# A change to a kernel

A Trainium2 kernel in raw Bass. Each change is traced through the code before it is run; then its result is given, and at the end why.

## The inputs

From the reference program:

~~~python
D_MODEL = 1024
BATCH = 1
SEQ = 256
DEPTH = 1
D_MIX = D_MODEL
D_A = D_MIX // 2
D_B = D_MIX - D_A
HEAD_CH = 64
N_HEADS_A = D_A // HEAD_CH
N_HEADS_B = D_B // HEAD_CH
CONV_A_WIDTH = 3
CONV_B_WIDTH = 31
D_IN = 3 * D_A + 2 * D_B
N_GROUPS = 4
EXPERTS_PER_GROUP = 8
N_EXPERTS = N_GROUPS * EXPERTS_PER_GROUP
TOP_K_IN_GROUP = 2
D_EXPERT = D_MODEL // 2
EPS = 1e-6
DEPTH_2 = 2
CHUNK = 64
HEAD_DIM = 64
H_A = 8
LEFT_CHUNKS = 8
REL_MAX = 256
H_B = 4
H_C = 8
H_IDX = 4
D_IDX = 64
TOPK_MAX = 256
H_X = 4
MEM_LEN = 256
D_FF = -(-8 * D_MODEL // (3 * 256)) * 256
QB = 128
ROPE_THETA = 10000.0
W_A = H_A * HEAD_DIM
W_B = H_B * 2 * HEAD_DIM
W_C = H_C * HEAD_DIM
IN_SPLITS = (W_A, W_A, W_A, W_B, W_B, W_B, W_C, W_C, W_C, H_IDX * D_IDX, D_IDX, H_IDX, 3 * D_MODEL)
N_IN = 3 * W_A + 3 * W_B + 3 * W_C + H_IDX * D_IDX + D_IDX + H_IDX + 3 * D_MODEL
REL_TABLE = CHUNK + REL_MAX
_drawn_inputs = setup_inputs
def setup_inputs(seed=0):
    out = dict(first_inputs(seed))
    for name, value in second_inputs(seed + 1).items():
        if name != "x":
            out[name + "_2"] = value
    return out
def setup_inputs(seed=0):
    import zlib
    import numpy as np
    out = dict(_drawn_inputs(seed))
    spreads = {}
    factors = {'b_route_group': 8.0, 'b_route_expert': 3.048, 'norm_cross_2': 6.014, 'mem_norm_2': 4.153}
    for name, (base, spread) in spreads.items():
        noise = np.random.default_rng([zlib.crc32(name.encode()), seed]).standard_normal(out[name].shape)
        drawn = base * np.exp(spread * noise) if base else spread * noise
        out[name] = __import__('jax').numpy.asarray(drawn.astype(out[name].dtype))
    for name, factor in factors.items():
        out[name] = (out[name] * factor).astype(out[name].dtype)
    return out
~~~

## The kernel

This version passes the check below. Parts that the changes do not touch are left out, as marked.

~~~python
from contextlib import ExitStack
import numpy as np
import concourse.bass as bass
from concourse import mybir
F32 = mybir.dt.float32
F32R = mybir.dt.float32r
I32 = mybir.dt.int32
ALU = mybir.AluOpType
ACT = mybir.ActivationFunctionType
AX = mybir.AxisListType
P = 128
SEQ = 256
D = 1024
KD = D // P
TT = SEQ // P
HALF = 512
D_A = 512
CH = 64
TAPS_A, TAPS_B = 3, 31
PAD_A, PAD_B = 1, 15
EPS = 1e-6
N_GROUPS, PER_GROUP = 4, 8
N_EXPERTS = N_GROUPS * PER_GROUP
PAIRS = N_EXPERTS // 2
D_EXPERT = 512
SLOTS = 64
MAX_PASSES = SEQ // SLOTS
LAYERS = 2
CHUNK = 64
REL = 320
REL_ROW = CHUNK + REL
TOPK = min(256, SEQ // 4)
D_FF = 2816
KF = D_FF // P
SCALE = float(CH) ** -0.5
NEG = -1.0e30
LAYER_LINKS = 124
TAKEN = -3.0e38
RING = 6
RAW = 3
PARTS = 4
PIECE = 4096
DUOS = 4
DUO = 1024
CONST = {}
# ... lines 46 to 51 left out
N_CONST = _at
# ... lines 53 to 68 left out
MIX_PIECES = [("w_in", c) for c in (3, 4, 0, 2, 1)] + [("w_out", 0), ("w_out", 1)]
MIX_SLOTS = [0, 1, 2, 3, 4, 5, 4]
Q_A, K_A, V_A, Q_B, K_B, V_B, Q_C, K_C, V_C = (("in", 512 * i, 512) for i in range(9))
IDX = ("in", 4608, 324)
GATES = [("in", 4932 + 512 * i, 512) for i in range(6)]
DOWN = [(0, 3), (3, 6), (6, 9), (9, 12), (12, 15), (15, 18), (18, 22)]
LAYER_PIECES = ([Q_A, K_A, V_A, Q_B, K_B, V_B, IDX] + GATES[:2] + [Q_C, K_C, V_C] + GATES[2:]
                + [("up", b) for b in range(3)] + [("out", 0), ("out", 1), ("kv_x",), ("q_x",), ("o_x",)]
                + [("gu", i) for i in range(KF // 2)] + [("down", i) for i in range(len(DOWN))])
N_MIX, N_LAYER = len(MIX_PIECES), len(LAYER_PIECES)
assert N_LAYER % RAW == 0
def is_split(piece):
    return piece[0] in ("out", "gu", "down") or (piece[0] == "in" and piece[2] == HALF)
def chunks_of(piece):
    if not is_split(piece):
        return 0
    return DOWN[piece[1]][1] - DOWN[piece[1]][0] if piece[0] == "down" else 4
SPLIT_THROUGH = [sum(chunks_of(p) for p in LAYER_PIECES[:i + 1]) for i in range(N_LAYER)]
DIRECT_THROUGH = [sum(not is_split(p) for p in LAYER_PIECES[:i + 1]) for i in range(N_LAYER)]
N_CHUNKS, N_DIRECT = SPLIT_THROUGH[-1], DIRECT_THROUGH[-1]
LAST_CHUNKS = N_CHUNKS - SPLIT_THROUGH[N_LAYER - RAW - 1]
LOADS = [2 if p[0] == "gu" else 1 for p in LAYER_PIECES]
EARLY = (["x0", "x1", "n_mix"] + [f"win{i}" for i in range(5)] + ["mem0", "mem1", "n_mem"]
         + ["ln_mean", "ln_var", "heads0", "heads1", "wout0", "wout1", "n_ffn", "tok0", "tok1", "logits", "rank"])
LATE = ["n_final"]
LAST = ["n_last", "out0", "out1"]
UNITS = ([("A", c, t) for c in range(4) for t in range(TT)] + [("B", c, t) for c in range(4) for t in range(TT)]
         + [("C", c, t) for c in range(4) for t in range(TT)] + [("X", c, t) for c in range(2) for t in range(TT)])
N_UNITS = len(UNITS)
ROPES = ["qb", "kb", "idx", "qc", "kc"]
# ... lines 99 to 111 left out
def gate_parts(starts, piece, gate):
    return {s + o: [("gates", piece + i, gate + i, o)] for i, s in enumerate(starts) for o in range(4)}
WORK = ([("norm", "mix"), ("lam",), ("proj", 0, "qa"), ("proj", 1, "ka"), ("proj_v", 2, "va"),
# ... lines 115 to 173 left out
WORK_SPLIT = with_splits(WORK)
POOL_CHUNKS = range(SPLIT_THROUGH[8], SPLIT_THROUGH[11])
def low_parts(n, on_pool):
    return sum((j in POOL_CHUNKS) == on_pool for j in range(n + 1))
NORM_OF = {0: "mix", 19: None, 24: "ffn"}
# ... lines 179 to 184 left out
        elif kind in ("proj", "proj_v"):
# ... lines 186 to 213 left out
def seat(names, before, at):
    units = others = 0
    for name in names:
        assert name not in at, name
        if name.startswith("u_"):
            d, units = units % 3, units + 1
        elif name.startswith("g_"):
            d = 3
        else:
            d, others = others % DUOS, others + 1
        at[name] = (d, before[d])
        before[d] += 1
def build(nc, x, mem, cst, vec1, vec2, relpad, w_in, w_out, w1, w3, w2, w_in_2, w_up_a, w_up_b, w_up_c,
# ... lines 227 to 235 left out
    with ExitStack() as ctx:
        def sb(name, shape, dt=F32):
            return ctx.enter_context(nc.sbuf_tensor(name, shape, dt))
        def sem(name):
            return ctx.enter_context(nc.semaphore(name))
        psum = ctx.enter_context(nc.psum_tensor("psum", [P, DUOS, DUO], F32))
        with ExitStack() as first_block:
            ring = first_block.enter_context(nc.sbuf_tensor("ring", [P, RING, PIECE], F32))
# ... lines 244 to 258 left out
        with ExitStack() as feed_forward:
            act_parts = feed_forward.enter_context(nc.sbuf_tensor("act_parts", [P, 2, 24, SEQ], F32R))
        act_hi, act_lo = act_parts[:, 0], act_parts[:, 1]
        big = sb("big", [P, 24 * SEQ])
        qk = sb("qk", [P, 16 * SEQ])
        vals = sb("vals", [P, 2, TT, HALF])
        outs = sb("outs", [P, 3, 4, SEQ])
# ... lines 266 to 277 left out
        def c(name):
            a, b = CONST[name]
            return consts[:, a:b]
        def g1(name):
            a, b = VEC1[name]
            return v1[:, a:b]
        def g2(name):
            a, b = VEC2[name]
            return v2[:, a:b]
        ident = c("ident")
# ... lines 288 to 292 left out
        tok_mix, tok_cross, tok_last = rtok[:, 4:6], rtok[:, 6:8], rtok[:, 8:10]
        def view(t, at, *dims):
            n = int(np.prod(dims))
            ap = t[:, at:at + n]
            if len(dims) == 2:
                return ap.rearrange("p (a b) -> p a b", a=dims[0])
            if len(dims) == 3:
                return ap.rearrange("p (a b c) -> p a b c", a=dims[0], b=dims[1])
            return ap
# ... lines 302 to 308 left out
        yT = view(big, 0, KD, SEQ)
        mem_std = score[:]
        root_heads = view(big, 4096, KD, SEQ)
        htok = view(big, 0, TT, D)
        sel = view(big, 2048, TT, 2, SLOTS)
        selw = view(big, 2048 + 256, TT, 2, SLOTS)
        xs = view(big, 2048 + 512, KD, P)
        selwT = view(big, 2048 + 512 + 1024, SEQ)
        silu1 = view(big, 3840 + 256, D_EXPERT)
        hid = view(big, 3840 + 768, D_EXPERT)
        hidT = view(big, 3840 + 1280, 4, P)
        ysb = view(qk, 0, D)
        gates = view(big, 0, 24, SEQ)
        heads = {n: view(qk, 4 * SEQ * i, 4, SEQ) for i, n in enumerate(("qa", "ka", "qb", "kb"))}
# ... lines 323 to 333 left out
        def small(*dims):
            n = int(np.prod(dims))
            at = used[0]
            used[0] += n
            assert used[0] <= 1024
            return view(route, at, *dims) if len(dims) > 1 else route[:, at:at + n]
        G, E = N_GROUPS, PER_GROUP
# ... lines 341 to 353 left out
        rank = small(TT, N_EXPERTS)
# ... lines 355 to 360 left out
        (ident_in, up_half, consts_in, mem_in, squares_a, x_in, vec2_in, turned, sq_ready, sums_done, std_ready, h_ready, x_ready,
         dve_chain, pad_ready, conv_a_ready, yb_raw, centred, silu_b, y_ready,
         logits_done, gexp_ready, gneg_ready, d12_ready, e12_ready, member_ready, ranks_done, passes_ready,
         sel_ready, gathered, xs_ready, selwT_ready, w1_done, w3_done, silu1_ready, hid_ready, hidT_done, hidT_ready,
         w2_done, ysb_ready, scat_done, scat_added, moe_chain,
         lam_dot, lam_exp, rot_done, cos_ready, rope_ready, idx_raw, idx_done, relu_ready, selneg_ready,
         scores_done, rowmax_ready, exp_ready, probs_ready, probsT_done, probsT_ready, attn_done, subln_ready,
# ... lines 368 to 370 left out
         act_ready, tanh_in) = (sem(n) for n in (
            "ident_in up_half consts_in mem_in squares_a x_in vec2_in turned sq_ready sums_done std_ready h_ready x_ready "
            "dve_chain pad_ready conv_a_ready yb_raw centred silu_b y_ready "
            "logits_done gexp_ready gneg_ready d12_ready e12_ready member_ready ranks_done passes_ready "
            "sel_ready gathered xs_ready selwT_ready w1_done w3_done silu1_ready hid_ready hidT_done hidT_ready "
            "w2_done ysb_ready scat_done scat_added moe_chain "
            "lam_dot lam_exp rot_done cos_ready rope_ready idx_raw idx_done relu_ready selneg_ready "
            "scores_done rowmax_ready exp_ready probs_ready probsT_done probsT_ready attn_done subln_ready "
# ... lines 379 to 382 left out
        def duo(name):
            return psum[:, seats[name][0], :]
        def enter(eng, name, l=0):
            d, n = seats[name]
            eng.wait_ge(duo_free[d], l * layer_tenancies[d] + n + 1)
        def freed(eng, name, l=0):
            d, n = seats[name]
            eng.wait_ge(duo_free[d], l * layer_tenancies[d] + n + 2)
        def free_of(name):
            return duo_free[seats[name][0]]
        def slot_of(i):
            return ring[:, MIX_SLOTS[i], :]
        def done_piece(eng, i):
            eng.wait_ge(piece_done, i + 1)
        def arrived(eng, i):
            eng.wait_ge(ring_full[MIX_SLOTS[i]], MIX_SLOTS[:i + 1].count(MIX_SLOTS[i]) * 16)
        def raw_of(i):
            return raw[:, i % RAW, :]
        def raw_arrived(eng, i, l):
            so_far = sum(LOADS[j] for j in range(i % RAW, i + 1, RAW))
            a_layer = sum(LOADS[j] for j in range(i % RAW, N_LAYER, RAW))
            eng.wait_ge(raw_full[i % RAW], (l * a_layer + so_far) * 16)
        def product_done(eng, i, l):
            if is_split(LAYER_PIECES[i]):
                eng.wait_ge(chunk_used, l * N_CHUNKS + SPLIT_THROUGH[i] + PARTS)
            else:
                eng.wait_ge(direct_done, l * N_DIRECT + DIRECT_THROUGH[i])
        def parts_ready(eng, n, l, before=0):
            if n in POOL_CHUNKS:
                eng.wait_ge(w_lo_pool_ready, l * len(POOL_CHUNKS) + low_parts(n, True))
            else:
                eng.wait_ge(w_lo_ready, (l - before) * (N_CHUNKS - len(POOL_CHUNKS)) + low_parts(n, False) + LAST_CHUNKS)
        def low_part(eng, n, l):
            eng.wait_ge(w_hi_ready, l * N_CHUNKS + n + 1)
            if eng is nc.gpsimd:
                eng.sem_inc(held, 1)
            return eng.tensor_tensor(chunk_part(w_lo, n), chunk_raw(n), chunk_part(w_hi, n).bitcast(F32), ALU.subtract)
        def raw_free(eng, i, l):
            before = (i - RAW) % N_LAYER
            if is_split(LAYER_PIECES[before]):
                parts_ready(eng, SPLIT_THROUGH[before] - 1, l, int(i < RAW))
            else:
                assert i >= RAW
                eng.wait_ge(direct_done, l * N_DIRECT + DIRECT_THROUGH[before])
        def chunk_source(n):
            i = next(j for j in range(N_LAYER) if SPLIT_THROUGH[j] > n)
            return i, n - (SPLIT_THROUGH[i] - chunks_of(LAYER_PIECES[i]))
        def chunk_raw(n):
            i, o = chunk_source(n)
            if LAYER_PIECES[i][0] == "down":
                return view(raw_of(i), o * D, KD, P)
            whole = view(raw_of(i), 0, KD, HALF)
            return whole[:, 2 * o:2 * o + 2, :] if is_values(i) else whole[:, :, o * P:(o + 1) * P]
        def is_values(i):
            return LAYER_PIECES[i] in (V_A, V_B, V_C)
        def buffer_user(n):
            if n >= PARTS:
                return n - PARTS
            return next(j for j in range(N_CHUNKS - PARTS, N_CHUNKS) if j % PARTS == n) - N_CHUNKS
        def chunk_part(parts, n):
            i, _ = chunk_source(n)
            dims = (2, HALF) if is_values(i) else (KD, P)
            return view(parts[:, n % PARTS, :], 0, *dims)
        def linker(eng, chain, per=0, index=0):
            linked = [0]
            def link(ins):
                linked[0] += 1
                ins.then_inc(chain, 1)
                eng.wait_ge(chain, index * per + linked[0])
            return link, linked
        def moe_ap(w):
            return w.rearrange("l e (k p) n -> (l e) p k n", p=P)
        w1_v, w3_v, w2_v = moe_ap(w1), moe_ap(w3), moe_ap(w2)
        def expert_cols(ap, q):
            return ap[:, :, bass.ds(q * 2, 2)].unsqueeze(3).broadcast_to([P, TT, 2, SLOTS])
        def unit_aps(u):
            kind, cc, qt = UNITS[u]
            nk = SEQ if kind == "X" else P * (qt + 1)
            if kind == "X":
                q, k = qx, kx
            else:
                q, k = {"A": (heads["qa"], heads["ka"]), "B": (heads["qb"], heads["kb"]),
                        "C": (heads["qc"], heads["kc"])}[kind]
            return kind, cc, qt, nk, q, k
        block = ctx.enter_context(nc.Block())
        @block.sync
        def _(sp):
            sp.dma_start(ident, cst[:, 0:P]).then_inc(ident_in, 16)
            sp.dma_start(xtok, x.rearrange("b (t p) d -> p (b t) d", p=P)).then_inc(x_in, 16)
            sp.dma_start(consts[:, P:N_CONST], cst[:, P:N_CONST]).then_inc(consts_in, 16)
# ... lines 473 to 484 left out
            def load_pair(q, n):
                for at, done, src, k, last in ((0, w1_done, w1_v, KD, 1), (2, w3_done, w3_v, KD, 3),
                                               (4, w2_done, w2_v, 4, N_MIX - 1)):
                    if n is None:
                        done_piece(sp, last)
                    else:
                        sp.wait_ge(done, n + 1)
                    for e in range(2):
                        sp.dma_start(view(ring[:, at + e, :], 0, k, PIECE // k),
                                     src[bass.ds(q * 2 + e, 1)].rearrange("a p k n -> (a p) k n")
                                     ).then_inc(moe_full[at + e], 16)
            load_pair(0, None)
            with sp.Fori(1, PAIRS) as q:
# ... lines 498 to 519 left out
                    def rows(w, k):
                        return w[bass.ds(l, 1)].rearrange("a (k p) n -> (a p) k n", p=P)
# ... lines 522 to 550 left out
        def _(pe):
            mm = pe.matmul
            def transpose_tokens(names, src):
                for half, name in enumerate(names):
                    enter(pe, name)
                    to = view(duo(name), 0, 4, SEQ)
                    for k in range(4):
                        for t in range(TT):
                            kk = half * 4 + k
                            last = pe.transpose(to[:, k, t * P:(t + 1) * P], src[:, t, kk * P:(kk + 1) * P], ident)
                    last.then_inc(turned, 1)
            def sums(name, mean, source, chunks, l=0):
                enter(pe, name, l)
                for k in range(chunks):
                    last = mm(duo(name)[:, 0:SEQ], mean, source[:, k, :], start=(k == 0), stop=(k == chunks - 1))
                last.then_inc(sums_done, 1)
            def project(w, name, rhs, done, l=0, chunks=4, k_chunks=KD, width=HALF):
                enter(pe, name, l)
                w = view(w, 0, k_chunks, width)
                to = view(duo(name), 0, 4, SEQ)
                for o in range(chunks):
                    for k in range(k_chunks):
                        last = mm(to[:, o, :], w[:, k, o * P:(o + 1) * P], rhs[:, k, :],
                                  start=(k == 0), stop=(k == k_chunks - 1))
                last.then_inc(done, 1)
            def split_chunk(i, o, to, l):
                n = SPLIT_THROUGH[i] - 4 + o
                parts_ready(pe, n, l)
                hi, lo = chunk_part(w_hi, n), chunk_part(w_lo, n)
                for k in range(KD):
                    mm(to, hi[:, k, :], h_hi[:, k, :], start=(k == 0), stop=False)
                    mm(to, lo[:, k, :], h_hi[:, k, :], start=False, stop=False)
                for k in range(KD):
                    last = mm(to, hi[:, k, :], h_lo[:, k, :], start=False, stop=(k == KD - 1))
                last.then_inc(chunk_used, 1)
            def layer_sums(which, l):
                at = {"mix": 0, "cross": 1, "ffn": 2}[which]
                pe.wait_ge(sums8_ready, l * 3 + at + 1)
                name = f"l_{which}"
                enter(pe, name, l)
                if which != "cross":
                    last = mm(duo(name)[:, 0:SEQ], c("mean_model"), sums8[:], start=True, stop=True)
                if which != "ffn":
                    for t in range(TT):
                        last = mm(duo(name)[:, SEQ + 2 * t:SEQ + 2 * t + 2], sums8[:, t * P:(t + 1) * P],
                                  c("mean_model")[:, 0:2], start=True, stop=True)
                last.then_inc(sums_done, 1)
# ... lines 598 to 633 left out
            def split_project(i, name, l):
                if i in NORM_OF:
                    first_project(i, name, l)
                    return
                enter(pe, name, l)
                for o in range(4):
                    split_chunk(i, o, view(duo(name), 0, 4, SEQ)[:, o, :], l)
# ... lines 641 to 697 left out
            n_pass = pe.value_load(passes[0:1, 0:1], min_val=1, max_val=MAX_PASSES)
            for credit in (w1_done, w3_done, w2_done):
                pe.sem_inc(credit, 1)
            def gather(n, follows):
                pe.wait_ge(sel_ready, n + 1)
                g = view(psum[:, 1, :], 0, KD, P)
                for k in range(KD):
                    for t in range(TT):
                        mm(g[:, k, :], htok[:, t, k * P:(k + 1) * P],
                           sel[:, t].rearrange("p e s -> p (e s)"), start=(t == 0), stop=(t == TT - 1))
                if follows:
                    pe.wait_ge(ysb_ready, n)
                for t in range(TT):
                    last = pe.transpose(psum[:, 2, t * P:(t + 1) * P], selw[:, t].rearrange("p e s -> p (e s)"), ident)
                last.then_inc(gathered, 1)
            def turn(n, more_follow):
                pe.wait_ge(xs_ready, n + 1)
                for at, bank, done in ((0, 0, w1_done), (2, 1, w3_done)):
                    for e in range(2):
                        pe.wait_ge(moe_full[at + e], n * 16 + 16)
                    for k in range(KD):
                        for e in range(2):
                            rows = slice(e * SLOTS, (e + 1) * SLOTS)
                            last = mm(psum[rows, 1, bank * 512:bank * 512 + 512], xs[:, k, rows],
                                      view(ring[:, at + e, :], 0, KD, D_EXPERT)[:, k, :],
                                      start=(k == 0), stop=(k == KD - 1), skip_group_check=True)
                    last.then_inc(done, 1)
                pe.wait_ge(hid_ready, n + 1)
                pe.wait_ge(scat_added, n * 2 + 2)
                for f in range(4):
                    last = pe.transpose(psum[:, 3, 512 + f * P:512 + (f + 1) * P], hid[:, f * P:(f + 1) * P], ident)
                last.then_inc(hidT_done, 1)
                pe.wait_ge(hidT_ready, n + 1)
                pe.wait_ge(selwT_ready, n + 1)
                for e in range(2):
                    pe.wait_ge(moe_full[4 + e], n * 16 + 16)
                for f in range(4):
                    for half in range(2):
                        for e in range(2):
                            rows = slice(e * SLOTS, (e + 1) * SLOTS)
                            last = mm(psum[rows, 2, half * 512:half * 512 + 512], hidT[:, f, rows],
                                      view(ring[:, 4 + e, :], 0, 4, D)[:, f, half * 512:half * 512 + 512],
                                      start=(f == 0), stop=(f == 3), skip_group_check=True)
                last.then_inc(w2_done, 1)
                if more_follow:
                    gather(n + 1, True)
                pe.wait_ge(ysb_ready, n + 1)
                for half, d in enumerate((0, 3)):
                    for k in range(4):
                        kk = half * 4 + k
                        last = mm(view(psum[:, d, :], 0, 4, SEQ)[:, k, :], ysb[:, kk * P:(kk + 1) * P], selwT,
                                  start=True, stop=True)
                    last.then_inc(scat_done, 1)
            with pe.Fori(0, n_pass) as p:
                gather(p * PAIRS, False)
                with pe.Fori(0, PAIRS - 1) as q:
                    turn(p * PAIRS + q, True)
                turn(p * PAIRS + (PAIRS - 1), False)
            pe.wait_ge(scat_added, n_pass * (2 * PAIRS) + 2)
            pe.wait_ge(sq_ready, 6)
            sums("n_final", c("mean_model"), sq, KD)
            pe.sem_inc(chunk_used, PARTS)
# ... lines 760 to 977 left out
        def _(act_e):
            nca = nc.scalar
            def f(out_ap, in_ap, func, **kw):
                return nca.activation(out_ap, in_ap, func, **kw)
            def copy(out_ap, in_ap):
                return nca.activation(out_ap, in_ap, ACT.Copy)
            def root(name, sums_no, l=0, per=0):
                act_e.wait_ge(sums_done, l * per + sums_no)
                return f(std[:], duo(name)[:, 0:SEQ], ACT.Sqrt, bias=eps[:])
# ... lines 987 to 996 left out
            done_piece(act_e, 0)
            copy(ub[:, :, PAD_B:PAD_B + SEQ], view(duo("win0"), 0, 4, SEQ)).then_inc(free_of("win0"), 1)
            done_piece(act_e, 1)
            f(sg, view(duo("win1"), 0, 4, SEQ), ACT.Sigmoid).then_inc(free_of("win1"), 1)
            done_piece(act_e, 2)
            copy(ua[:, :, PAD_A:PAD_A + SEQ], view(duo("win2"), 0, 4, SEQ)).then_inc(free_of("win2"), 1)
            done_piece(act_e, 4)
            copy(ab, view(duo("win4"), 0, 4, SEQ)).then_inc(free_of("win4"), 1)
            for half in range(2):
                act_e.wait_ge(turned, half + 3)
                copy(hT[:, half * 4:half * 4 + 4, :], view(duo(f"mem{half}"), 0, 4, SEQ)).then_inc(free_of(f"mem{half}"), 1)
            freed(act_e, "mem0")
            freed(act_e, "mem1")
# ... lines 1010 to 1030 left out
            root("n_ffn", 7).then_inc(std_ready, 1)
            for t in range(TT):
                act_e.wait_ge(turned, 5 + t)
                copy(htok[:, t, :], duo(f"tok{t}")).then_inc(free_of(f"tok{t}"), 1)
            act_e.wait_ge(gneg_ready, 1)
            f(gexp, gexp, ACT.Exp).then_inc(gexp_ready, 1)
            act_e.wait_ge(d12_ready, 1)
            f(e12, d12, ACT.Exp).then_inc(e12_ready, 1)
            act_e.wait_ge(passes_ready, 1)
            n_pass = act_e.value_load(passes[0:1, 0:1], min_val=1, max_val=MAX_PASSES)
            def gathered_tokens(n):
                act_e.wait_ge(gathered, n + 1)
                copy(xs, view(psum[:, 1, :], 0, KD, P)).then_inc(xs_ready, 1)
            def combination():
                copy(selwT, psum[:, 2, 0:SEQ]).then_inc(selwT_ready, 1)
            def turn(n, more_follow):
                act_e.wait_ge(w1_done, n + 2)
                f(silu1, psum[:, 1, 0:512], ACT.Silu).then_inc(silu1_ready, 1)
                act_e.wait_ge(hidT_done, n + 1)
                copy(hidT, view(psum[:, 3, 512:1024], 0, 4, P)).then_inc(hidT_ready, 1)
                act_e.wait_ge(w2_done, n + 2)
                copy(ysb, psum[:, 2, :]).then_inc(ysb_ready, 1)
                if more_follow:
                    gathered_tokens(n + 1)
                act_e.wait_ge(scat_done, n * 2 + 2)
                if more_follow:
                    combination()
            with act_e.Fori(0, n_pass) as p:
                gathered_tokens(p * PAIRS)
                combination()
                with act_e.Fori(0, PAIRS - 1) as q:
                    turn(p * PAIRS + q, True)
                turn(p * PAIRS + (PAIRS - 1), False)
            act_e.wait_ge(scat_added, n_pass * (2 * PAIRS) + 2)
            f(sq[:], xT[:], ACT.Square).then_inc(sq_ready, 1)
            root("n_final", 8).then_inc(std_ready, 1)
            with act_e.Fori(0, LAYERS) as l:
                for w in WORK_SPLIT:
                    kind = w[0]
                    if kind == "split":
# ... lines 1071 to 1074 left out
                        act_e.wait_ge(chunk_used, l * N_CHUNKS + PARTS + buffer_user(n) + 1)
                        copy(chunk_part(w_hi, n), chunk_raw(n)).then_inc(w_hi_ready, 1)
                    elif kind == "norm" and w[1] != "cross":
                        for half in range(2):
# ... lines 1079 to 1097 left out
                    elif kind == "proj" and w[2] not in ("qa", "ka"):
                        product_done(act_e, w[1], l)
                        name = w[2]
                        copy(heads[name], view(duo(f"p_{name}"), 0, 4, SEQ)).then_inc(free_of(f"p_{name}"), 1)
                    elif kind == "proj_v":
                        product_done(act_e, w[1], l)
# ... lines 1104 to 1178 left out
        def _(v):
            link, linked = linker(v, dve_chain)
            def wide(ap, shape):
                return ap.broadcast_to(shape)
            def gained(gain, half):
                part = slice(half * 4, half * 4 + 4)
                v.tensor_tensor(hT[:, part, :], xT[:, part, :], gain[:, part].unsqueeze(2).broadcast_to([P, 4, SEQ]),
                                ALU.mult).then_inc(xg_ready, 1)
            def over_chunks():
                v.tensor_reduce(sums8[:], sq[:].rearrange("p k t -> p t k"), AX.X, ALU.add).then_inc(sums8_ready, 1)
            def norm(name, std_no, src, gain, dst):
                v.wait_ge(std_ready, std_no)
                link(v.reciprocal(rstd[:], std[:]))
                for k in range(KD):
                    last = v.scalar_tensor_tensor(dst[:, k, :], src[:, k, :], gain[:, k:k + 1], rstd[:], ALU.mult, ALU.mult)
                    if k == 0:
                        last.then_inc(free_of(name), 1)
                last.then_inc(h_ready, 1)
# ... lines 1197 to 1230 left out
            v.tensor_tensor(cb, cb, duo("ln_mean")[:, 0:SEQ].unsqueeze(1).broadcast_to([P, 4, SEQ]),
                            ALU.subtract).then_inc(centred, 1)
            v.wait_ge(centred, 1)
            v.sem_inc(free_of("ln_mean"), 1)
# ... lines 1235 to 1263 left out
            for half in range(2):
                done_piece(v, 5 + half)
                part = xT[:, half * 4:half * 4 + 4, :]
                v.tensor_tensor(part, part, view(duo(f"wout{half}"), 0, 4, SEQ), ALU.add).then_inc(free_of(f"wout{half}"), 1)
            norm("n_ffn", 5, xT, g1("norm_ffn"), hT)
            v.wait_ge(logits_done, 1)
            nl = G + N_EXPERTS
            v.tensor_tensor(logit, view(duo("logits"), 0, TT, nl),
                            g1("route_b").unsqueeze(1).broadcast_to([P, TT, nl]), ALU.add).then_inc(free_of("logits"), 1)
            freed(v, "logits")
            lg, lex = logit[:, :, 0:G], logit[:, :, G:nl]
            def bc(ap, n):
                return ap.broadcast_to([P, TT, n])
            def first_of(dst, values_ap, peak, tmp, tmp_max, n):
                order = c("first")[:, 0:n].unsqueeze(1).broadcast_to([P, TT, n])
                link(v.tensor_tensor(tmp, values_ap, bc(peak, n), ALU.is_equal))
                link(v.tensor_tensor(tmp, tmp, order, ALU.mult))
                link(v.tensor_reduce(tmp_max, tmp, AX.X, ALU.max))
                link(v.tensor_tensor(dst, tmp, bc(tmp_max, n), ALU.is_equal))
            link(v.tensor_reduce(gmax, lg, AX.X, ALU.max))
            v.tensor_tensor(gexp, lg, bc(gmax, G), ALU.subtract).then_inc(gneg_ready, 1)
            first_of(gone, lg, gmax, gc, gcm, G)
            gone8 = gone.rearrange("p t g -> p (t g)").unsqueeze(2).broadcast_to([P, TT * G, E])
# ... lines 1287 to 1293 left out
            link(v.tensor_reduce(m2, le2, AX.X, ALU.max))
            v.tensor_tensor(d12, m2, m1, ALU.subtract).then_inc(d12_ready, 1)
            first_of(f2, le2, m2, fc, fm, E)
            v.wait_ge(gexp_ready, 1)
# ... lines 1298 to 1322 left out
            v.sem_inc(free_of("rank"), 1)
# ... lines 1324 to 1328 left out
            v.wait_ge(passes_ready, 1)
            n_pass = v.value_load(passes[0:1, 0:1], min_val=1, max_val=MAX_PASSES)
            v.sem_inc(scat_added, 2)
            slots = c("iota").unsqueeze(1).unsqueeze(1).broadcast_to([P, TT, 2, SLOTS])
            def choose(q, n):
                v.tensor_tensor(sel, slots, expert_cols(rank, q), ALU.is_equal).then_inc(moe_chain, 1)
                v.wait_ge(moe_chain, n + 1)
                v.tensor_tensor(selw, sel, expert_cols(combine2, q), ALU.mult).then_inc(sel_ready, 1)
            def turn(q, n, more_follow):
                v.wait_ge(silu1_ready, n + 1)
                v.wait_ge(w3_done, n + 2)
                v.tensor_tensor(hid, silu1, psum[:, 1, 512:1024], ALU.mult).then_inc(hid_ready, 1)
                if more_follow:
                    choose(q + 1, n + 1)
                for half, d in enumerate((0, 3)):
                    v.wait_ge(scat_done, n * 2 + half + 1)
                    part = xT[:, half * 4:half * 4 + 4, :]
                    v.tensor_tensor(part, part, view(psum[:, d, :], 0, 4, SEQ), ALU.add).then_inc(scat_added, 1)
            with v.Fori(0, n_pass) as p:
                choose(0, p * PAIRS)
                with v.Fori(0, PAIRS - 1) as q:
                    turn(q, p * PAIRS + q, True)
                turn(PAIRS - 1, p * PAIRS + (PAIRS - 1), False)
                v.tensor_scalar(rank, rank, -float(SLOTS), None, ALU.add).then_inc(shifted, 1)
                v.wait_ge(shifted, p + 1)
            v.wait_ge(scat_added, n_pass * (2 * PAIRS) + 2)
            norm("n_final", 6, xT, g1("norm_final"), xT)
            v.wait_ge(h_ready, 4)
            with v.Fori(0, LAYERS) as l:
                link, linked = linker(v, layer_chain, LAYER_LINKS, l)
                for w in WORK_SPLIT:
# ... lines 1360 to 1367 left out
                    elif kind == "h_low":
# ... lines 1369 to 1371 left out
                        v.tensor_tensor(h_lo[:, part, :], hT[:, part, :], h_hi[:, part, :].bitcast(F32),
                                        ALU.subtract).then_inc(h_lo_ready, 1)
                    elif w == ("norm", "cross"):
                        v.wait_ge(sq_ready, l * 4 + 6 + 3)
# ... lines 1376 to 1589 left out
    turn = np.zeros((P, P), f)
    for to in range(P):
# ... lines 1592 to 1604 left out
def kernel(x, norm_mix_g, w_in, conv_a_w, conv_b_w, conv_b_bias, ln_b_g, ln_b_b, beta_a, beta_b, w_out,
# ... lines 1606 to 1611 left out
    def cols(a):
        a = np.asarray(a)
        a = a.reshape(-1, a.shape[-1] // P, P)
        return np.transpose(a, (2, 0, 1)).reshape(P, -1)
    def rows(a):
        a = np.asarray(a).reshape(1, -1)
        return np.broadcast_to(a, (P, a.shape[1]))
# ... lines 1619 to 1641 left out
    args = [nc.dram_tensor(n, a.shape, mybir.dt.from_np(a.dtype), kind="ExternalInput").ap() for n, a in arrays.items()]
    out = nc.dram_tensor("out", (1, SEQ, D), F32, kind="ExternalOutput").ap()
# ... lines 1644 to 1646 left out
~~~

## The check

Each version is built for the chip and then run in the instruction-level simulator with its race detector on. The run must end, and the outputs must be finite and agree with the reference within bounds. A version can fail by a data race, a semaphore race, a deadlock, NaN or inf, wrong values, a read of memory that it has not written, or a refusal by the build. The simulator fills memory that was never written with NaN and refuses most reads of bytes that still belong to an earlier tile. The race detector takes semaphore waits and drains, with what follows from them, as order. Queue order serves between TensorE's matmuls and transposes, except in the row-tile case below; on another engine it does not order a compute instruction's write after an earlier compute instruction's read, whatever the distance. It also counts as data races, when nothing orders them, two engines on one PSUM bank and 32-partition quadrant, reads included; two matmuls from different row tiles of one tiling mode into one bank and quadrant; and two Pool instructions in which different Q7 cores both read or both write the same 16 partitions, the cores being counted from each operand's start partition. A wait on an engine's compute instruction covers its earlier compute instructions. Most reads of SBUF or PSUM bytes last written under another tensor's name are refused, padding included.

## Change 1, to the kernel above

~~~diff
--- before.py
+++ after.py
@@ -259,6 +259,8 @@
         with ExitStack() as feed_forward:
             act_parts = feed_forward.enter_context(nc.sbuf_tensor("act_parts", [P, 2, 24, SEQ], F32R))
         act_hi, act_lo = act_parts[:, 0], act_parts[:, 1]
+        with ExitStack() as experts:
+            moe_parts = experts.enter_context(nc.sbuf_tensor("moe_parts", [P, 2 * TT * D + TT * 4 * SLOTS], F32R))
         big = sb("big", [P, 24 * SEQ])
         qk = sb("qk", [P, 16 * SEQ])
         vals = sb("vals", [P, 2, TT, HALF])
@@ -309,14 +311,14 @@
         yT = view(big, 0, KD, SEQ)
         mem_std = score[:]
         root_heads = view(big, 4096, KD, SEQ)
-        htok = view(big, 0, TT, D)
-        sel = view(big, 2048, TT, 2, SLOTS)
-        selw = view(big, 2048 + 256, TT, 2, SLOTS)
-        xs = view(big, 2048 + 512, KD, P)
-        selwT = view(big, 2048 + 512 + 1024, SEQ)
-        silu1 = view(big, 3840 + 256, D_EXPERT)
-        hid = view(big, 3840 + 768, D_EXPERT)
-        hidT = view(big, 3840 + 1280, 4, P)
+        htok_hi, htok_lo = view(moe_parts, 0, TT, D), view(moe_parts, TT * D, TT, D)
+        sel = view(moe_parts, 2 * TT * D, TT, 4 * SLOTS)
+        selw = view(big, 4608, TT, 4 * SLOTS)
+        selwT = view(big, 5120, 2, SEQ)
+        silu1 = view(big, 5632, D_EXPERT)
+        hid = view(qk, D, D_EXPERT)
+        hidT = view(qk, D + D_EXPERT, 4, P)
+        xs = outs[:, 0:2].rearrange("p a k n -> p (a k) n")
         ysb = view(qk, 0, D)
         gates = view(big, 0, 24, SEQ)
         heads = {n: view(qk, 4 * SEQ * i, 4, SEQ) for i, n in enumerate(("qa", "ka", "qb", "kb"))}
@@ -361,7 +363,7 @@
         (ident_in, up_half, consts_in, mem_in, squares_a, x_in, vec2_in, turned, sq_ready, sums_done, std_ready, h_ready, x_ready,
          dve_chain, pad_ready, conv_a_ready, yb_raw, centred, silu_b, y_ready,
          logits_done, gexp_ready, gneg_ready, d12_ready, e12_ready, member_ready, ranks_done, passes_ready,
-         sel_ready, gathered, xs_ready, selwT_ready, w1_done, w3_done, silu1_ready, hid_ready, hidT_done, hidT_ready,
+         sel_ready, gathered, xs_ready, selT_done, selwT_ready, htok_hi_ready, htok_ready, w1_done, w3_done, silu1_ready, hid_ready, hidT_done, hidT_ready,
          w2_done, ysb_ready, scat_done, scat_added, moe_chain,
          lam_dot, lam_exp, rot_done, cos_ready, rope_ready, idx_raw, idx_done, relu_ready, selneg_ready,
          scores_done, rowmax_ready, exp_ready, probs_ready, probsT_done, probsT_ready, attn_done, subln_ready,
@@ -372,7 +374,7 @@
             "ident_in up_half consts_in mem_in squares_a x_in vec2_in turned sq_ready sums_done std_ready h_ready x_ready "
             "dve_chain pad_ready conv_a_ready yb_raw centred silu_b y_ready "
             "logits_done gexp_ready gneg_ready d12_ready e12_ready member_ready ranks_done passes_ready "
-            "sel_ready gathered xs_ready selwT_ready w1_done w3_done silu1_ready hid_ready hidT_done hidT_ready "
+            "sel_ready gathered xs_ready selT_done selwT_ready htok_hi_ready htok_ready w1_done w3_done silu1_ready hid_ready hidT_done hidT_ready "
             "w2_done ysb_ready scat_done scat_added moe_chain "
             "lam_dot lam_exp rot_done cos_ready rope_ready idx_raw idx_done relu_ready selneg_ready "
             "scores_done rowmax_ready exp_ready probs_ready probsT_done probsT_ready attn_done subln_ready "
@@ -451,10 +453,10 @@
                 eng.wait_ge(chain, index * per + linked[0])
             return link, linked
         def moe_ap(w):
-            return w.rearrange("l e (k p) n -> (l e) p k n", p=P)
+            return w.rearrange("l e (p k) n -> (l e) p k n", p=P)
         w1_v, w3_v, w2_v = moe_ap(w1), moe_ap(w3), moe_ap(w2)
         def expert_cols(ap, q):
-            return ap[:, :, bass.ds(q * 2, 2)].unsqueeze(3).broadcast_to([P, TT, 2, SLOTS])
+            return ap[:, :, bass.ds(q * 4, 4)].unsqueeze(3).broadcast_to([P, TT, 4, SLOTS])
         def unit_aps(u):
             kind, cc, qt = UNITS[u]
             nk = SEQ if kind == "X" else P * (qt + 1)
@@ -698,37 +700,60 @@
             n_pass = pe.value_load(passes[0:1, 0:1], min_val=1, max_val=MAX_PASSES)
             for credit in (w1_done, w3_done, w2_done):
                 pe.sem_inc(credit, 1)
-            def gather(n, follows):
-                pe.wait_ge(sel_ready, n + 1)
-                g = view(psum[:, 1, :], 0, KD, P)
-                for k in range(KD):
-                    for t in range(TT):
-                        mm(g[:, k, :], htok[:, t, k * P:(k + 1) * P],
-                           sel[:, t].rearrange("p e s -> p (e s)"), start=(t == 0), stop=(t == TT - 1))
-                if follows:
-                    pe.wait_ge(ysb_ready, n)
+            pe.wait_ge(htok_ready, TT)
+            def gather(n, duos):
+                pe.wait_ge(sel_ready, duos + 1)
+                for half, d in enumerate((0, 3)):
+                    pe.wait_ge(scat_added, n * 2 + half + 1)
+                    g = view(psum[:, d, :], 0, 4, SEQ)
+                    for k in range(4):
+                        kk = half * 4 + k
+                        for t in range(TT):
+                            for part in (htok_hi, htok_lo):
+                                last = mm(g[:, k, :], part[:, t, kk * P:(kk + 1) * P], sel[:, t, :],
+                                          start=(t == 0 and part is htok_hi), stop=(t == TT - 1 and part is htok_lo))
+                    last.then_inc(gathered, 1)
+            def turn_weights(pair):
                 for t in range(TT):
-                    last = pe.transpose(psum[:, 2, t * P:(t + 1) * P], selw[:, t].rearrange("p e s -> p (e s)"), ident)
-                last.then_inc(gathered, 1)
-            def turn(n, more_follow):
-                pe.wait_ge(xs_ready, n + 1)
+                    last = pe.transpose(psum[:, 1, t * P:(t + 1) * P], selw[:, t, pair * P:(pair + 1) * P], ident)
+                last.then_inc(selT_done, 1)
+            def scatter(n, at, half):
+                d = (0, 3)[half]
+                if half == 0:
+                    pe.wait_ge(ysb_ready, n + 1)
+                pe.wait_ge(scat_added, n * 2 + half + 1)
+                for k in range(4):
+                    kk = half * 4 + k
+                    last = mm(view(psum[:, d, :], 0, 4, SEQ)[:, k, :], ysb[:, kk * P:(kk + 1) * P], selwT[:, at, :],
+                              start=True, stop=True)
+                last.then_inc(scat_done, 1)
+            def turn(n, duos, pair, more_follow):
+                if pair == 0:
+                    pe.wait_ge(xs_ready, duos * 2 + 2)
+                pe.wait_ge(selwT_ready, n + 2)
                 for at, bank, done in ((0, 0, w1_done), (2, 1, w3_done)):
                     for e in range(2):
                         pe.wait_ge(moe_full[at + e], n * 16 + 16)
                     for k in range(KD):
                         for e in range(2):
                             rows = slice(e * SLOTS, (e + 1) * SLOTS)
-                            last = mm(psum[rows, 1, bank * 512:bank * 512 + 512], xs[:, k, rows],
+                            cols = slice(pair * P + e * SLOTS, pair * P + (e + 1) * SLOTS)
+                            last = mm(psum[rows, 1, bank * 512:bank * 512 + 512], xs[:, k, cols],
                                       view(ring[:, at + e, :], 0, KD, D_EXPERT)[:, k, :],
                                       start=(k == 0), stop=(k == KD - 1), skip_group_check=True)
                     last.then_inc(done, 1)
+                scatter(n, 1 - pair, 0)
                 pe.wait_ge(hid_ready, n + 1)
-                pe.wait_ge(scat_added, n * 2 + 2)
                 for f in range(4):
-                    last = pe.transpose(psum[:, 3, 512 + f * P:512 + (f + 1) * P], hid[:, f * P:(f + 1) * P], ident)
+                    last = pe.transpose(psum[:, 2, f * P:(f + 1) * P], hid[:, f * P:(f + 1) * P], ident)
                 last.then_inc(hidT_done, 1)
+                scatter(n, 1 - pair, 1)
+                if pair == 0:
+                    turn_weights(1)
+                elif more_follow:
+                    gather(n + 1, duos + 1)
+                    turn_weights(0)
                 pe.wait_ge(hidT_ready, n + 1)
-                pe.wait_ge(selwT_ready, n + 1)
                 for e in range(2):
                     pe.wait_ge(moe_full[4 + e], n * 16 + 16)
                 for f in range(4):
@@ -739,21 +764,17 @@
                                       view(ring[:, 4 + e, :], 0, 4, D)[:, f, half * 512:half * 512 + 512],
                                       start=(f == 0), stop=(f == 3), skip_group_check=True)
                 last.then_inc(w2_done, 1)
-                if more_follow:
-                    gather(n + 1, True)
-                pe.wait_ge(ysb_ready, n + 1)
-                for half, d in enumerate((0, 3)):
-                    for k in range(4):
-                        kk = half * 4 + k
-                        last = mm(view(psum[:, d, :], 0, 4, SEQ)[:, k, :], ysb[:, kk * P:(kk + 1) * P], selwT,
-                                  start=True, stop=True)
-                    last.then_inc(scat_done, 1)
             with pe.Fori(0, n_pass) as p:
-                gather(p * PAIRS, False)
-                with pe.Fori(0, PAIRS - 1) as q:
-                    turn(p * PAIRS + q, True)
-                turn(p * PAIRS + (PAIRS - 1), False)
-            pe.wait_ge(scat_added, n_pass * (2 * PAIRS) + 2)
+                gather(p * PAIRS, p * (PAIRS // 2))
+                turn_weights(0)
+                with pe.Fori(0, PAIRS // 2 - 1) as q:
+                    for pair in range(2):
+                        turn(p * PAIRS + q * 2 + pair, p * (PAIRS // 2) + q, pair, True)
+                for pair in range(2):
+                    turn(p * PAIRS + (PAIRS - 2 + pair), p * (PAIRS // 2) + (PAIRS // 2 - 1), pair, False)
+            for half in range(2):
+                scatter(n_pass * PAIRS, 1, half)
+            pe.wait_ge(scat_added, n_pass * (2 * PAIRS) + 4)
             pe.wait_ge(sq_ready, 6)
             sums("n_final", c("mean_model"), sq, KD)
             pe.sem_inc(chunk_used, PARTS)
@@ -1031,37 +1052,41 @@
             root("n_ffn", 7).then_inc(std_ready, 1)
             for t in range(TT):
                 act_e.wait_ge(turned, 5 + t)
-                copy(htok[:, t, :], duo(f"tok{t}")).then_inc(free_of(f"tok{t}"), 1)
+                copy(htok_hi[:, t, :].rearrange("q (k p) -> q k p", k=KD),
+                     duo(f"tok{t}").rearrange("q (p k) -> q k p", k=KD)).then_inc(htok_hi_ready, 1)
             act_e.wait_ge(gneg_ready, 1)
             f(gexp, gexp, ACT.Exp).then_inc(gexp_ready, 1)
             act_e.wait_ge(d12_ready, 1)
             f(e12, d12, ACT.Exp).then_inc(e12_ready, 1)
             act_e.wait_ge(passes_ready, 1)
             n_pass = act_e.value_load(passes[0:1, 0:1], min_val=1, max_val=MAX_PASSES)
-            def gathered_tokens(n):
-                act_e.wait_ge(gathered, n + 1)
-                copy(xs, view(psum[:, 1, :], 0, KD, P)).then_inc(xs_ready, 1)
-            def combination():
-                copy(selwT, psum[:, 2, 0:SEQ]).then_inc(selwT_ready, 1)
-            def turn(n, more_follow):
+            def gathered_tokens(duos):
+                for half, d in enumerate((0, 3)):
+                    act_e.wait_ge(gathered, duos * 2 + half + 1)
+                    copy(xs[:, half * 4:half * 4 + 4, :], view(psum[:, d, :], 0, 4, SEQ)).then_inc(xs_ready, 1)
+            def combination(n, pair):
+                act_e.wait_ge(selT_done, n + 2)
+                copy(selwT[:, pair, :], psum[:, 1, 0:SEQ]).then_inc(selwT_ready, 1)
+            def turn(n, duos, pair, more_follow):
                 act_e.wait_ge(w1_done, n + 2)
                 f(silu1, psum[:, 1, 0:512], ACT.Silu).then_inc(silu1_ready, 1)
                 act_e.wait_ge(hidT_done, n + 1)
-                copy(hidT, view(psum[:, 3, 512:1024], 0, 4, P)).then_inc(hidT_ready, 1)
+                copy(hidT, view(psum[:, 2, 0:512], 0, 4, P)).then_inc(hidT_ready, 1)
+                if pair == 1 and more_follow:
+                    gathered_tokens(duos + 1)
+                if pair == 0 or more_follow:
+                    combination(n + 1, 1 - pair)
                 act_e.wait_ge(w2_done, n + 2)
                 copy(ysb, psum[:, 2, :]).then_inc(ysb_ready, 1)
-                if more_follow:
-                    gathered_tokens(n + 1)
-                act_e.wait_ge(scat_done, n * 2 + 2)
-                if more_follow:
-                    combination()
             with act_e.Fori(0, n_pass) as p:
-                gathered_tokens(p * PAIRS)
-                combination()
-                with act_e.Fori(0, PAIRS - 1) as q:
-                    turn(p * PAIRS + q, True)
-                turn(p * PAIRS + (PAIRS - 1), False)
-            act_e.wait_ge(scat_added, n_pass * (2 * PAIRS) + 2)
+                gathered_tokens(p * (PAIRS // 2))
+                combination(p * PAIRS, 0)
+                with act_e.Fori(0, PAIRS // 2 - 1) as q:
+                    for pair in range(2):
+                        turn(p * PAIRS + q * 2 + pair, p * (PAIRS // 2) + q, pair, True)
+                for pair in range(2):
+                    turn(p * PAIRS + (PAIRS - 2 + pair), p * (PAIRS // 2) + (PAIRS // 2 - 1), pair, False)
+            act_e.wait_ge(scat_added, n_pass * (2 * PAIRS) + 4)
             f(sq[:], xT[:], ACT.Square).then_inc(sq_ready, 1)
             root("n_final", 8).then_inc(std_ready, 1)
             with act_e.Fori(0, LAYERS) as l:
@@ -1266,6 +1291,17 @@
                 part = xT[:, half * 4:half * 4 + 4, :]
                 v.tensor_tensor(part, part, view(duo(f"wout{half}"), 0, 4, SEQ), ALU.add).then_inc(free_of(f"wout{half}"), 1)
             norm("n_ffn", 5, xT, g1("norm_ffn"), hT)
+            for t in range(TT):
+                v.wait_ge(htok_hi_ready, t + 1)
+                v.tensor_tensor(htok_lo[:, t, :].rearrange("q (k p) -> q k p", k=KD),
+                                duo(f"tok{t}").rearrange("q (p k) -> q k p", k=KD),
+                                htok_hi[:, t, :].rearrange("q (k p) -> q k p", k=KD).bitcast(F32),
+                                ALU.subtract).then_inc(htok_ready, 1)
+                v.wait_ge(htok_ready, t + 1)
+                v.sem_inc(free_of(f"tok{t}"), 1)
+            v.memset(ysb, 0.0).then_inc(ysb_ready, 1)
+            v.memset(selwT[:, 1, :], 0.0).then_inc(selwT_ready, 1)
+            v.sem_inc(selT_done, 1)
             v.wait_ge(logits_done, 1)
             nl = G + N_EXPERTS
             v.tensor_tensor(logit, view(duo("logits"), 0, TT, nl),
@@ -1329,29 +1365,40 @@
             v.wait_ge(passes_ready, 1)
             n_pass = v.value_load(passes[0:1, 0:1], min_val=1, max_val=MAX_PASSES)
             v.sem_inc(scat_added, 2)
-            slots = c("iota").unsqueeze(1).unsqueeze(1).broadcast_to([P, TT, 2, SLOTS])
-            def choose(q, n):
-                v.tensor_tensor(sel, slots, expert_cols(rank, q), ALU.is_equal).then_inc(moe_chain, 1)
-                v.wait_ge(moe_chain, n + 1)
-                v.tensor_tensor(selw, sel, expert_cols(combine2, q), ALU.mult).then_inc(sel_ready, 1)
-            def turn(q, n, more_follow):
-                v.wait_ge(silu1_ready, n + 1)
-                v.wait_ge(w3_done, n + 2)
-                v.tensor_tensor(hid, silu1, psum[:, 1, 512:1024], ALU.mult).then_inc(hid_ready, 1)
-                if more_follow:
-                    choose(q + 1, n + 1)
+            slots = c("iota").unsqueeze(1).unsqueeze(1).broadcast_to([P, TT, 4, SLOTS])
+            def choose(q, duos):
+                v.tensor_tensor(sel.rearrange("p t (e s) -> p t e s", s=SLOTS), slots, expert_cols(rank, q), ALU.is_equal
+                                ).then_inc(moe_chain, 1)
+                v.wait_ge(moe_chain, duos + 1)
+                v.tensor_tensor(selw.rearrange("p t (e s) -> p t e s", s=SLOTS),
+                                sel.bitcast(F32).rearrange("p t (e s) -> p t e s", s=SLOTS), expert_cols(combine2, q), ALU.mult
+                                ).then_inc(sel_ready, 1)
+            def add_scattered(n):
                 for half, d in enumerate((0, 3)):
                     v.wait_ge(scat_done, n * 2 + half + 1)
                     part = xT[:, half * 4:half * 4 + 4, :]
                     v.tensor_tensor(part, part, view(psum[:, d, :], 0, 4, SEQ), ALU.add).then_inc(scat_added, 1)
+            def turn(q, n, duos, pair, more_follow):
+                v.wait_ge(silu1_ready, n + 1)
+                v.wait_ge(w3_done, n + 2)
+                v.tensor_tensor(hid.rearrange("s (f p) -> s f p", f=4), silu1.rearrange("s (p f) -> s f p", f=4),
+                                psum[:, 1, 512:1024].rearrange("s (p f) -> s f p", f=4), ALU.mult).then_inc(hid_ready, 1)
+                add_scattered(n)
+                if pair == 0 and more_follow:
+                    v.wait_ge(selT_done, n + 3)
+                    choose(q + 1, duos + 1)
             with v.Fori(0, n_pass) as p:
-                choose(0, p * PAIRS)
-                with v.Fori(0, PAIRS - 1) as q:
-                    turn(q, p * PAIRS + q, True)
-                turn(PAIRS - 1, p * PAIRS + (PAIRS - 1), False)
+                v.wait_ge(selT_done, p * PAIRS + 1)
+                choose(0, p * (PAIRS // 2))
+                with v.Fori(0, PAIRS // 2 - 1) as q:
+                    for pair in range(2):
+                        turn(q, p * PAIRS + q * 2 + pair, p * (PAIRS // 2) + q, pair, True)
+                for pair in range(2):
+                    turn(PAIRS // 2 - 1, p * PAIRS + (PAIRS - 2 + pair), p * (PAIRS // 2) + (PAIRS // 2 - 1), pair, False)
                 v.tensor_scalar(rank, rank, -float(SLOTS), None, ALU.add).then_inc(shifted, 1)
                 v.wait_ge(shifted, p + 1)
-            v.wait_ge(scat_added, n_pass * (2 * PAIRS) + 2)
+            add_scattered(n_pass * PAIRS)
+            v.wait_ge(scat_added, n_pass * (2 * PAIRS) + 4)
             norm("n_final", 6, xT, g1("norm_final"), xT)
             v.wait_ge(h_ready, 4)
             with v.Fori(0, LAYERS) as l:
~~~

### Trace

1. Hunks in order.
 - Allocation: `moe_parts`, F32R, 2·2·1024+2·4·64 = 4608 words, opened and closed before `big`.
 - Views: `htok_hi` 0..2048, `htok_lo` 2048..4096 and `sel` 4096..4608 in `moe_parts`; `selw` 4608..5120, `selwT` 5120..5632, `silu1` 5632..6144 in `big`; `ysb`, `hid`, `hidT` in `qk` 0..2048; `xs` in `outs`.
 - Semaphores: `selT_done`, `htok_hi_ready`, `htok_ready` are new.
 - `moe_ap`: rows go from (k p) to (p k); `expert_cols` takes four experts.
 - PE: gather writes duos 0 and 3 per four experts; `turn_weights` writes duo 1; scatter of turn n-1 moves into turn n; hid is transposed into duo 2; a final scatter is added.
 - ACT: `htok_hi` copy, `gathered_tokens` and `combination` reshaped.
 - DVE: `htok_lo`, memsets, credits, `choose`, `add_scattered`, final add.

2. Does the overlay collide? `moe_parts` is released before `big` (6144 words), so if the space is reused they share a base. It would cover words 0..4608 of `big`, and the first `big` view in the expert phase, `selw`, starts at 4608. Views end at 6144, the exact size. `xs` uses `outs[:, 0:2]`, 8×256 words, KD by 256 slots. `gates` and `heads` are layer views, written anew under their own names. `act_parts` spans 49152 bytes = `big` 24576 + `qk` 16384 + `vals` 8192, so the same pattern already stands. Some views in the left-out lines cannot be checked.

3. Row permutation. `w1` row p·8+k now sits at [p, k]. `htok_hi` is written by `"q (p k) -> q k p"`, so block kk holds features p·8+kk, and gather delivers them as `xs[p, kk]`. `w2` row is p·4+k; `hid` is written from sources viewed as `"s (p f) -> s f p"`, so block f holds p·4+f. Output columns are unchanged. The values line up, and hi+lo against a 0/1 `sel` keeps precision.

4. Token read. ACT waits `turned` 5+t, copies, and raises `htok_hi_ready`; DVE waits t+1 before reading the same duo, so no bank is shared in time. `tok0` and `tok1` come 18th and 19th from zero in EARLY, duos 2 and 3, so ACT on `tok1` and DVE on `tok0` are apart. The removed `free_of` increment is replaced by `v.sem_inc(free_of(f"tok{t}"), 1)` after `htok_ready` t+1. One increment each, so the tenancy count stands.
 Could DVE stall everyone? It waits for ACT, ACT for PE transposes after `norm`; none of these needs the later logits work on DVE. No cycle.

5. Credits. `ysb_ready` 1, `selwT_ready` 1, `selT_done` 1, `scat_added` 2, `w*_done` 1. Could another engine's increment meet a wait early? ACT's first `selwT_ready` and `ysb_ready` increments follow PE's gather, which waits `sel_ready` 1 from a later DVE instruction. PE's first `selT_done` follows it too. Ordered.

6. First trip. PE gather(0,0): `sel_ready` 1, `scat_added` 1 and 2 met by the credit; `gathered` 2; `turn_weights(0)` gives `selT_done` 2. ACT copies `xs` (`xs_ready` 2) and `selwT[:,0]` (`selwT_ready` 2). Turn 0 waits `xs_ready` 2 and `selwT_ready` 2: both met, and both reads of duos 0, 3 and 1 are complete before PE writes them. Scatter(0,1,·) multiplies zeroed `ysb` by zeroed `selwT[:,1]`, finite zeros. DVE adds: `scat_added` 4.
 `turn_weights(1)` gives `selT_done` 3; ACT combination(1,1) waits 0+1+2 = 3 and raises `selwT_ready` to 3; turn 1 waits 3.

7. Does `turn_weights(1)` hit duo 1 bank 0 while ACT reads it for Silu? PE has passed `hid_ready` n+1, which DVE raises after `silu1_ready`. Closed. DVE reads bank 1 after `silu1_ready` n+1, so after ACT's Silu has read bank 0. The next w1 waits `selwT_ready` n+2, so the combination read has ended; the next w3 has `hid_ready` behind it.

8. Duo 2: hid transposes write it while ACT may copy the previous `ysb`? `scatter(n, ..., 0)` just before waits `ysb_ready` n+1; with the memset that is n ACT copies, so copy n-1 is done. The w2 products wait `hidT_ready` n+1. The removed wait on `scat_added` n·2+2 is no longer needed there, as duo 3 is not the transpose target.

9. Turn 1, pair 1. Scatter halves wait `scat_added` 3 and 4. gather(2,1) waits `sel_ready` 2: DVE chose in turn 0 after `selT_done` 3, which PE raised without needing choose. It also waits `scat_added` 5 and 6: turn 1's adds, whose scatters PE has already issued. So duos 0 and 3 are drained. ACT has copied `hidT`, then waits `gathered` 3 and 4; PE waits `hidT_ready` only afterwards. No cycle. Turn 2 waits `xs_ready` 4 before scattering over duo 0, protecting ACT's read.

10. SBUF reuse. `sel` and `selw`: choose at n=0 waits `selT_done` 3, after gather and both transposes. `xs`: `gathered` lies after w1/w3. `hid`: DVE waits `w3_done` n+2, after the previous transposes. `silu1`: `w1_done` n+2 follows `hid_ready` n. `hidT`: `hidT_done` follows the previous w2. `ysb`: `w2_done` n+2 follows scatter(n). `selwT[:,1-pair]`: its scatter precedes the `turn_weights` that ACT waits for.

11. Last turns and second pass. Turn 14 with False still runs `turn_weights(1)` and combination(15,1); `selT_done` 17 at pass end. DVE waits 16+1 = 17 at p=1; PE then makes 18 = n+2 for n=16. gather(16,8) waits `sel_ready` 9 and `scat_added` 33, 34 (2+32 present). `moe_chain` wait is 9. `rank` is rewritten after the is_equal read was awaited by `moe_chain`. Final scatter with N turns waits `ysb_ready` N+1; adds bring `scat_added` to 2N+4, the number in all three closing waits. Repeated adds into `xT` are ordered, as PE waits `scat_added` before the next `scat_done`.

12. Legality. Each DVE operation has one PSUM input, as the Trainium skill's PSUM page allows at most one. Outputs to PSUM come from PE only, 256 to 512 columns in one bank. Gather groups in one bank complete before the next `start`, so clearing bits loses nothing. F32R outputs and `bitcast(F32)` reads follow `h_lo`. `choose` keeps three free dimensions.

13. Early memset of `ysb` in `qk` and of `selwT` over `root_heads`: DVE has passed `htok_hi_ready` and `htok_ready`, so the earlier ACT and DVE compute on them is done. Other early users of `qk`, `outs` and `big` stand partly in left-out lines (convolve).

14. No fault is found. The riskiest access is PE's reuse of duos 0 and 3 for gather and scatter in turn; `pe.wait_ge(scat_added, n * 2 + half + 1)` with `pe.wait_ge(xs_ready, duos * 2 + 2)` closes it. The forecast is a pass, with residual doubt over unseen overlays.

Verdict before the run: it passes the check (chance of passing: 82 in 100).

### Result

The version passed the check. It also gave the right result on a Trainium2 chip.

## Why change 1 passed

A near version failed with a semaphore race:

~~~text
SemaphoreRace: DVE (I-7647) waits for semaphore $153 htok_ready >= 2, which can be met by DVE (I-7645) (incremented it to 2) and also by Activation (I-6041) (incremented it to 3): on hardware the wait may pass after either.
~~~

From that version to this one (the hunks that bear on the fault; 2 others are left out):

~~~diff
--- before.py
+++ after.py
@@ -701,5 +701,5 @@
             for credit in (w1_done, w3_done, w2_done):
                 pe.sem_inc(credit, 1)
-            pe.wait_ge(htok_ready, 2 * TT)
+            pe.wait_ge(htok_ready, TT)
             def gather(n, duos):
                 pe.wait_ge(sel_ready, duos + 1)
@@ -1054,5 +1054,5 @@
                 act_e.wait_ge(turned, 5 + t)
                 copy(htok_hi[:, t, :].rearrange("q (k p) -> q k p", k=KD),
-                     duo(f"tok{t}").rearrange("q (p k) -> q k p", k=KD)).then_inc(htok_ready, 1)
+                     duo(f"tok{t}").rearrange("q (p k) -> q k p", k=KD)).then_inc(htok_hi_ready, 1)
             act_e.wait_ge(gneg_ready, 1)
             f(gexp, gexp, ACT.Exp).then_inc(gexp_ready, 1)
@@ -1293,10 +1293,10 @@
             norm("n_ffn", 5, xT, g1("norm_ffn"), hT)
             for t in range(TT):
-                v.wait_ge(htok_ready, 2 * t + 1)
+                v.wait_ge(htok_hi_ready, t + 1)
                 v.tensor_tensor(htok_lo[:, t, :].rearrange("q (k p) -> q k p", k=KD),
                                 duo(f"tok{t}").rearrange("q (p k) -> q k p", k=KD),
                                 htok_hi[:, t, :].rearrange("q (k p) -> q k p", k=KD).bitcast(F32),
                                 ALU.subtract).then_inc(htok_ready, 1)
-                v.wait_ge(htok_ready, 2 * t + 2)
+                v.wait_ge(htok_ready, t + 1)
                 v.sem_inc(free_of(f"tok{t}"), 1)
             v.memset(ysb, 0.0).then_inc(ysb_ready, 1)
~~~

The place that could most easily break is the token split. ACT copies `htok_hi`, DVE subtracts to make `htok_lo`, and DVE then frees the duo with `v.sem_inc(free_of(f"tok{t}"), 1)`.

In the near version both engines raised `htok_ready`, and DVE waited `2 * t + 1` and then `2 * t + 2`. For t=0 the second wait is for 2. ACT's copy of `tok1` waits only `turned`, 5 + 1, so nothing orders its increment after DVE's first subtract.

The message names that case: `htok_ready >= 2` can be met by DVE I-7645, which made it 2, or by Activation I-6041, which made it 3 in that run. If ACT came first, the wait could pass before the subtract finished, and `tok0` would be freed while DVE still read it (not run).

Here ACT's copy increments `htok_hi_ready` and only DVE increments `htok_ready`. A count of t + 1 on either names one engine's instruction of iteration t, and `pe.wait_ge(htok_ready, TT)` needs both subtracts. The rule behind the message, for increments of 1 as here, is that an increment the wait did not count must be ordered after the wait or after the increments it counted. The credits on shared semaphores stay safe because the later engines' increments follow `sel_ready`, a later DVE instruction.

The trace in hindsight. The forecast was right. Step 4 came closest: it follows ACT raising `htok_hi_ready`, DVE waiting t+1 and the release after `htok_ready` t+1. It never states that each semaphore has a single incrementing engine, and step 5 puts the early-increment question only to the credits.

Step 12 is false in "256 to 512 columns in one bank": `turn_weights` and the `hid` transposes write P = 128 columns each. Its "Each DVE operation has one PSUM input" is false too: both operations of `choose` and the two memsets have none, so only "at most one" holds. The counts `selT_done` 17 at pass end and `scat_added` 2N+4 hold.

Steps 2 and 13 rested partly on left-out lines for other users of `big`, `qk` and `outs`; the pass settles that the check meets no refused read or race there.

To carry over. When one engine's result is refined by a second engine in a loop, check whether both raise the same semaphore and whether the first engine can run an iteration ahead; if so, an intermediate count does not name one instruction.
